# A change to a kernel

A Trainium2 kernel in raw Bass. Each change is traced through the code before it is run; then its result is given, and at the end why.

## The inputs

From the reference program:

~~~python
D_MODEL = 1024
BATCH = 1
SEQ = 512
DEPTH = 2
N_BRANCHES = 4
BRANCH_WIDTH = D_MODEL // 4
HEAD_DIM = 64
N_HEADS = BRANCH_WIDTH // HEAD_DIM
HGRN_CHUNK = 64
IDX_HEADS = 8
IDX_DIM = 32
TOPK_MAX = 256
Q_BLOCK = 128
ROPE_THETA = 10000.0
RWKV_W_LORA = 32
RWKV_A_LORA = 32
RWKV_V_LORA = 32
RWKV_G_LORA = 64
RWKV_COLS = 3 * BRANCH_WIDTH + RWKV_W_LORA + RWKV_A_LORA + RWKV_G_LORA
D_FF = 4 * D_MODEL
NORM_EPS = 1e-6
RWKV_GN_EPS = 64e-5
MASK_VALUE = -1e30
COL_SIZES = (
    BRANCH_WIDTH, BRANCH_WIDTH, BRANCH_WIDTH, BRANCH_WIDTH,
    BRANCH_WIDTH, BRANCH_WIDTH, BRANCH_WIDTH,
    IDX_HEADS * IDX_DIM, IDX_DIM, IDX_HEADS,
    RWKV_COLS,
    BRANCH_WIDTH, BRANCH_WIDTH, BRANCH_WIDTH, N_HEADS,
    N_BRANCHES * D_MODEL,
)
IN_COLS = sum(COL_SIZES)
kernel_name = 'hybrid_gated_hgrn2_dsa_rwkv7_fox'
F32 = jnp.float32
_drawn_inputs = setup_inputs
def setup_inputs(seed: int = 0) -> dict:
    key = jax.random.key(seed)
    ks = jax.random.split(key, 32)
    W = BRANCH_WIDTH
    def nrm(k, shape, scale):
        return scale * jax.random.normal(k, shape, F32)
    def gain(k, n):
        return 1.0 + nrm(k, (DEPTH, n), 0.02)
    return {
        'x': nrm(ks[0], (BATCH, SEQ, D_MODEL), 1.0),
        'norm_mix_pre': gain(ks[1], D_MODEL),
        'norm_mix_post': gain(ks[2], D_MODEL),
        'norm_mlp_pre': gain(ks[3], D_MODEL),
        'norm_mlp_post': gain(ks[4], D_MODEL),
        'w_in': nrm(ks[5], (DEPTH, D_MODEL, IN_COLS), D_MODEL ** -0.5),
        'w_branch': nrm(ks[6], (DEPTH, N_BRANCHES, W, D_MODEL), W ** -0.5),
        'w_out': nrm(ks[7], (DEPTH, D_MODEL, D_MODEL), D_MODEL ** -0.5),
        'hgrn_lb_logits': nrm(ks[8], (DEPTH, W), 1.0),
        'hgrn_norm_w': gain(ks[9], HEAD_DIM),
        'fox_f_bias': 2.0 + nrm(ks[10], (DEPTH, N_HEADS), 0.5),
        'rwkv_mu': jax.random.uniform(ks[11], (DEPTH, RWKV_COLS), F32),
        'rwkv_w0': -3.0 + nrm(ks[12], (DEPTH, W), 1.0),
        'rwkv_w2': nrm(ks[13], (DEPTH, RWKV_W_LORA, W), 0.5 * RWKV_W_LORA ** -0.5),
        'rwkv_a0': nrm(ks[14], (DEPTH, W), 0.5),
        'rwkv_a2': nrm(ks[15], (DEPTH, RWKV_A_LORA, W), RWKV_A_LORA ** -0.5),
        'rwkv_g2': nrm(ks[16], (DEPTH, RWKV_G_LORA, W), RWKV_G_LORA ** -0.5),
        'rwkv_k_k': 0.85 + nrm(ks[17], (DEPTH, W), 0.05),
        'rwkv_k_a': 1.0 + nrm(ks[18], (DEPTH, W), 0.05),
        'rwkv_r_k': nrm(ks[19], (DEPTH, N_HEADS, HEAD_DIM), 0.1),
        'rwkv_ln_w': gain(ks[20], W),
        'rwkv_ln_b': nrm(ks[21], (DEPTH, W), 0.02),
        'rwkv_v0': nrm(ks[22], (DEPTH - 1, W), 0.5),
        'rwkv_v1': nrm(ks[23], (DEPTH - 1, W, RWKV_V_LORA), W ** -0.5),
        'rwkv_v2': nrm(ks[24], (DEPTH - 1, RWKV_V_LORA, W), RWKV_V_LORA ** -0.5),
        'w_up': nrm(ks[25], (DEPTH, D_MODEL, D_FF), D_MODEL ** -0.5),
        'w_down': nrm(ks[26], (DEPTH, D_FF, D_MODEL), D_FF ** -0.5),
    }
def setup_inputs(seed=0):
    import zlib
    import numpy as np
    out = dict(_drawn_inputs(seed))
    spreads = {}
    factors = {'norm_mlp_pre': 2.72,
     'norm_mlp_post': 2.907,
     'hgrn_norm_w': 13.517,
     'rwkv_ln_w': 19.107,
     'rwkv_ln_b': 18.539,
     'norm_mix_post': 2.749,
     'fox_f_bias': 5.521,
     'rwkv_r_k': 4.058}
    for name, (base, spread) in spreads.items():
        noise = np.random.default_rng([zlib.crc32(name.encode()), seed]).standard_normal(out[name].shape)
        drawn = base * np.exp(spread * noise) if base else spread * noise
        out[name] = jnp.asarray(drawn.astype(out[name].dtype))
    for name, factor in factors.items():
        out[name] = (out[name] * factor).astype(out[name].dtype)
    return out
~~~

## The kernel

This version passes the check below. Parts that the changes do not touch are left out, as marked.

~~~python
import numpy as np
import concourse.bass as bass
from concourse import mybir
from contextlib import ExitStack
LAYERS, T, D = 2, 512, 1024
P = 128
KT = D // P
W = D // 4
HD = 64
H = W // HD
NT = T // P
FT = W // P
IH, IDIM, TOPK = 8, 32, min(256, T // 4)
# ... lines 14 to 40 left out
DENSE = [(name, i) + UNIT[name] for name, i0, i1 in ORDER for i in range(i0, i1)]
MLP0 = len(DENSE)
BANK0 = -MLP0 % 4
INDEX = {(n, i): k for k, (n, i, _, _) in enumerate(DENSE)}
# ... lines 45 to 68 left out
SLOT = [slot_of(c) for c in range(CHUNKS)]
# ... lines 70 to 74 left out
assert all(SLOT[CHUNK_OF[INDEX[(n, 0)]]] < SLOTS - 1 for n in ("ai", "bv", "dv"))
BEFORE = [max((b for b in range(c) if SLOT[b] == SLOT[c]), default=None) for c in range(CHUNKS)]
OUT0 = CHUNK_OF[INDEX[("out", 0)]]
# ... lines 78 to 83 left out
def schedule():
    reach, taken, gated = {}, {}, {}
    at = 0
    def place(key, steps, limit):
        nonlocal at
        at = max(at, min(at + steps, END[INDEX[limit]]))
        reach[key], taken[key], gated[key] = at, at - TAKE_LAG, at - GATE_LAG
    def all_of(key, last):
        nonlocal at
        end = END[INDEX[last]]
        at = max(at, end)
# ... lines 95 to 97 left out
    for lv in range(8):
        place(("a_level", lv), FILL["a_level"][lv], ("cl", 0))
    for c in range(NT + 1):
        place(("a_keys", c), FILL["a_keys"], ("cl", 0))
    for c in range(NT):
        place(("a_chunk", c), FILL["a_chunk"], ("cl", 0))
    for i in range(2):
        place(("a_norm", i), FILL["a_norm"], ("cl", 0))
    all_of("B", ("bv", 1))
    for r in range(7):
        place(("b_rope", r), FILL["b_rope"][r], ("branch0", KT - 1))
    for i in range(3 * IH):
        place(("b_ix", i), FILL["b_ix"], ("branch0", KT - 1))
    for r in range(TOPK // 8):
        place(("b_topk", r), FILL["b_topk"][r // 8] + 2 * (r == TOPK // 8 - 1), ("gate1", 3))
    taken[("b_topk", TOPK // 8 - 1)] = at
    held = at
    for i in range(16):
        for n in range(2):
            place(("b_att", i, n), FILL["b_att"][n][i % 2], ("gate1", 3))
            taken[("b_att", i, n)] = held
    all_of("C", ("gate1", 3))
    place("c_start", FILL["c_start"], ("gate2", 2))
    for i in range(2):
        place(("c_prep", i), FILL["c_prep"][i], ("gate2", 2))
    for g in range(NT // 2):
        for n in range(2):
            place(("c_mask", g, n), FILL["c_mask"][n], ("gate2", 2))
        for lv in range(1, 7):
            for n in range(2):
                place(("c_level", g, lv, n), FILL["c_level"][n], ("gate2", 2))
        for c in (2 * g, 2 * g + 1):
            for i in range(4 - c % 2):
                place(("c_out", c, i), FILL["c_out"][c % 2][i], ("gate2", 2))
    for i in range(2):
        place(("c_norm", i), FILL["c_norm"], ("dv", 1))
    all_of("D", ("gate2", 3))
    for i in range(4):
        place(("d_prep", i), FILL["d_prep"][i], ("gate3", 3))
    taken[("d_prep", 3)] = at
    held = at
    for i in range(16):
        for n in range(2):
            place(("d_att", i, n), FILL["d_att"][n], ("gate3", 3))
            taken[("d_att", i, n)] = held
    all_of("branches", ("branch3", KT - 1))
# ... lines 144 to 150 stand in the diff
PC, _n = {}, 0
for name, n in (("pre", 8), ("post", 8), ("mpre", 8), ("mpost", 8), ("hgw", 1), ("lb0", 2), ("lb1", 2),
                ("foxb", 1), ("mu", 7), ("w0", 2), ("a0", 2), ("kk", 2), ("ka", 2), ("rk", 2), ("lnw", 2),
                ("lnb", 2), ("v0", 2), ("flag", 1)):
    PC[name] = _n
# ... lines 156 to 159 left out
for name, n in (("ones", P), ("eps", 1), ("ident", P), ("blk", P), ("roth", P), ("roti", P), ("rep", P), ("reprot", P),
# ... lines 161 to 165 left out
LEVELS = [2 ** i for i in range(7)]
NM = len(LEVELS) * P + (len(LEVELS) - 1) * HD
def constants():
    c = np.zeros((P, NCON), np.float32)
    i, j = np.arange(P)[:, None], np.arange(P)[None, :]
    put = lambda name, v: c.__setitem__((slice(None), slice(CC[name], CC[name] + v.shape[1])), v)
    put("ident", (i == j) * 1.0)
    put("ones", np.ones((P, P)))
    put("blk", (i // HD == j // HD) * 1.0)
    def rot(dim):
        half, r = dim // 2, j % dim
        return np.where((r < half) & (i == j + half), -1.0, 0.0) + np.where((r >= half) & (i == j - half), 1.0, 0.0)
# ... lines 178 to 191 left out
    m, low = np.zeros((P, len(LEVELS), P), np.float32), np.zeros((P, len(LEVELS) - 1, HD), np.float32)
    for k, n in enumerate(LEVELS):
# ... lines 194 to 208 left out
    def at(self, layer, k):
        return self.handle, layer * self.per_layer + k
    def up(self, times=1):
        self.count += times
        return self.handle, 1
def trunk_kernel(nc, x_in, wproj, wmerge, wrest, par_in, con_in, mask_in, rope_in, out):
# ... lines 215 to 217 left out
    MUL, ADD, SUB = ALU.mult, ALU.add, ALU.subtract
    ctx = ExitStack()
    with ctx:
# ... lines 221 to 230 left out
        def signal(name, per_layer):
            signals.append(Signal(ctx.enter_context(nc.semaphore(name)), name, per_layer))
            return signals[-1]
        x = sb("x", [P, KT, T])
        hn = [sb(f"hn_{n}", [P, KT, T], f32r) for n in ("hi", "lo")]
        y0 = nc.sbuf_base
        y = [sb(f"y_{n}", [P, 2, FT, T], f32r) for n in ("hi", "lo")]
# ... lines 238 to 248 left out
        slab = sb("slab", [P, 20, FT * T])
        assert nc.sbuf_base == slab0 + 20 * FT * T * 4
        wx = [nc.alloc_sbuf_tensor_at(f"wx_{n}", [P, 2, CH], dt, offset=slab0 + i * FT * T * 4)
              for n, dt, i in (("hi", f32r, 4), ("lo", f32r, 6), ("raw", f32, 6))]
        wy = [nc.alloc_sbuf_tensor_at(f"wy_{n}", [P, 2, CH], dt, offset=y0 + i * 2 * FT * T * 4)
              for n, dt, i in (("hi", f32r, 0), ("lo", f32r, 1), ("raw", f32, 1))]
# ... lines 255 to 258 left out
        cum = [nc.alloc_sbuf_tensor_at(f"cum_{n}", [P, T], f32r, offset=slab0 + (4 * FT + i) * T * 4) for i, n in enumerate(("hi", "lo"))]
        xsq = mix
        u = [nc.alloc_sbuf_tensor_at(f"u_{n}", [P, KT, T], f32r, offset=slab0 + (8 + 4 * i) * FT * T * 4)
             for i, n in enumerate(("hi", "lo"))]
# ... lines 263 to 277 left out
        ps = [ctx.enter_context(nc.psum_tensor(f"bank{i}", [P, 512], f32)) for i in range(8)]
        def S(i, half=None):
            v = slab[:, i, :].rearrange("p (t n) -> p t n", t=FT)
            return v if half is None else v[:, half, :]
        def C(name, lo=0, hi=P, n=P):
            return con[lo:hi, CC[name]:CC[name] + n]
        def pcol(name, i=0, lo=0, hi=P):
            return par[lo:hi, PC[name] + i:PC[name] + i + 1]
        def gain_col(name, m):
            return npre[:, m:m + 1] if name == "npre" else pcol(name, m)
        def heads(ap):
            return ap.rearrange("p (h t) -> p h t", t=P)
        def over_heads(ap):
            return ap[:, None, :].to_broadcast([P, H, P])
        def over_pair(ap):
            return ap[:, None, :].to_broadcast([P, 2 * H, P])
        def halves(ap, n, half):
# ... lines 295 to 303 stand in the diff
            m = len(LEVELS) * P + k * HD
            return msk[:, m:m + HD]
        def eyes(n):
            return C("eye2", n=HD)[:, None, :].to_broadcast([P, n, HD])
        def half(i):
            return slab[:, i // 2, (i % 2) * T:(i % 2 + 1) * T]
        c_lt = [half(24), rstd[:, :]]
        c_halves = [half(25), half(26), half(27), half(28), y_f[:, 0, :], half(31)]
        c_turned = half(29)
# ... lines 313 to 364 left out
        a_ln = signal("a_log_gate_ready", 1)
        a_sig = signal("a_sigmoids_ready", 4)
        a_diff = signal("a_decay_exponents_ready", 7)
        a_exp = signal("a_decays_ready", 7)
        a_ops = signal("a_level_operands_ready", 8)
# ... lines 370 to 377 stand in the diff
        a_o_used = signal("a_outputs_taken", NT)
        a_su = signal("a_state_update_ready", NT)
        a_st = signal("a_state_ready", NT + 1)
        a_sq = signal("a_squared", 2)
        a_ss = signal("a_sum_ready", 2)
# ... lines 383 to 390 left out
        b_rope = signal("b_rope_done", 7)
        b_ix = signal("b_index_scores_ready", IH * 3)
# ... lines 393 to 463 left out
        def _(sp):
# ... lines 465 to 487 left out
            for layer in layers():
                def rows(src, per_layer, at, n=1):
                    return src[layer * per_layer + at:layer * per_layer + at + n]
                for c in range(SLOTS + EXTRA, MLP_CHUNK0):
# ... lines 492 to 497 left out
                    elif name == "out":
# ... lines 499 to 503 left out
                        if i == 3:
                            sp.wait_ge(*dense_done.at(layer, INDEX[("branch3", KT - 1)] + 1))
# ... lines 506 to 531 left out
        def _(pe):
# ... lines 533 to 535 left out
            for L in layers():
# ... lines 537 to 559 left out
                def dense(place_):
                    for s_ in range(step[0], REACH[place_]):
# ... lines 562 to 571 left out
                        if kind == "tm":
                            tt = 2 * i + k // 4
                            pair = SLOT[c - i]
# ... lines 575 to 586 left out
                def enter():
                    for n in range(2):
                        for pair in (1 - n, n):
                            if n == 0 and (L or pair == 0):
                                pe.wait_ge(*w_split.at(L, 4 - 2 * pair))
                            for k in range(KT):
# ... lines 593 to 597 left out
                                if pair == 1 - n:
                                    pe.wait_ge(*h_ready.at(L, n * KT + k + 1))
                                for d in (2 * pair, 2 * pair + 1):
# ... lines 601 to 603 left out
                                if (n, pair, k) == (0, 1, 2) and L:
                                    last_half(L - 1)
                                if (n, pair, k) == (1, 1, 3):
                                    pe.wait_ge(*entry_added.at(L, 1))
                                    mm(ps[5][:, :], C("ones"), xsq[:, 0, :]).then_inc(*sumsq.up())
# ... lines 609 to 615 left out
                def half_sum(b, n, first, last, *terms):
                    for k, term in enumerate(terms):
                        ins = mm(ps[b][:, HALF[n]], C("ones"), term[:, HALF[n]], start=first and k == 0, stop=last and k == len(terms) - 1)
                    if last:
                        ins.then_inc(*sumsq.up())
                def attention(which, q, k, v, pt):
                    base = 16 * which
                    def logits(p):
# ... lines 624 to 628 left out
                        for side in range(2):
                            lo = side * HD
                            ins = mm(ps[4 + side][:, 0:n], q[lo:lo + HD, t, b * P:(b + 1) * P], k[lo:lo + HD, t, 0:n],
# ... lines 632 to 637 left out
                    def transposed(i):
# ... lines 639 to 641 left out
                        for j in range(i // H + 1):
                            ins = pe.transpose(ps[6][:, j * P:(j + 1) * P], S(6 + i % 4 // 2, i % 2)[:, j * P:(j + 1) * P],
                                               C("ident"))
# ... lines 645 to 659 left out
                    dense(("d_prep", 2) if which else ("b_topk", TOPK // 8 - 3))
                    logits(1)
                    dense(("d_prep", 3) if which else ("b_topk", TOPK // 8 - 1))
# ... lines 663 to 680 left out
                def lora_out(i_, b):
                    lo = i_ // FT * 32
                    t = i_ % FT
                    mm(ps[b][:, :], lora[lo:lo + 32, t * P:(t + 1) * P], S(15, 0)[lo:lo + 32, :], start=True, stop=True)\
# ... lines 685 to 689 left out
                for tt in range(NT):
                    ins = pe.transpose(ps[7][:, tt * P:(tt + 1) * P], rstd[:, tt * P:(tt + 1) * P], C("ident"))
                ins.then_inc(*rstd_tr.up())
                dense("A")
                pe.wait_ge(*rstd_col.at(L, 1))
                pe.wait_ge(*dve_took.at(L, TAKEN_BY["dve"][INDEX[("aq", 1)]]))
                k_ = S(1)
# ... lines 697 to 731 stand in the diff
                for c in range(NT):
                    pe.wait_ge(*a_st.at(L, c + 1))
                    pe.wait_ge(*a_tr_used.at(L, c + 1))
                    if c:
                        pe.wait_ge(*a_o_used.at(L, c))
                    for t in range(FT):
                        for lo in (0, HD):
                            mm(ps[5][lo:lo + HD, t * P:(t + 1) * P], st[lo:lo + HD, t, :], S(6)[lo:lo + HD, t, c * P:(c + 1) * P],
# ... lines 740 to 746 stand in the diff
                        lo, t = (h % 2) * HD, h // 2
                        ins = mm(ps[6][lo:lo + HD, t * HD:(t + 1) * HD], kh_[:, c, h * HD:(h + 1) * HD],
                                 v_[:, c, h * HD:(h + 1) * HD], start=True, stop=True)
                    ins.then_inc(*a_su.up())
                    dense(("a_chunk", c))
                dense(("a_norm", 0))
                pe.wait_ge(*a_sq.at(L, 2))
                for t in range(FT):
                    mm(ps[4 + t][:, :], C("blk"), S(19, t), start=True, stop=True).then_inc(*a_ss.up())
                dense(("a_norm", 1))
                dense("B")
                pe.wait_ge(*a_var.at(L, 1))
                pe.wait_ge(*act_took.at(L, TAKEN_BY["act"][INDEX[("bs", 0)]]))
                for tt in range(NT):
                    ins = pe.transpose(ps[7][:, tt * P:(tt + 1) * P], small[:, tt * P:(tt + 1) * P], C("ident"))
                ins.then_inc(*b_iwt.up())
                for r, (src, t, con_name) in enumerate(((8, 0, "roth"), (8, 1, "roth"), (9, 0, "roth"), (9, 1, "roth"),
                                                        (11, 0, "roti"), (11, 1, "roti"))):
                    if r >= 2:
                        pe.wait_ge(*b_rope.at(L, r - 1))
                    mm(ps[4 + r % 2][:, :], C(con_name), S(src, t), start=True, stop=True).then_inc(*b_rot.up())
                    dense(("b_rope", r))
                mm(ps[6][:, :], C("rep", 0, IDIM), small[0:IDIM, :], start=True, stop=True).then_inc(*b_rep.up())
                pe.wait_ge(*b_rope.at(L, 5))
                mm(ps[4][:, :], C("reprot", 0, IDIM), small[0:IDIM, :], start=True, stop=True).then_inc(*b_rot.up())
                dense(("b_rope", 6))
                pe.wait_ge(*b_rope.at(L, 7))
                pe.wait_ge(*b_iwc.at(L, 1))
                n_ix = 0
                for b in range(1, NT):
                    for t in range(2):
                        if n_ix:
                            pe.wait_ge(*b_relu.at(L, n_ix))
                        for j in range(4):
                            lo = j * IDIM
                            mm(ps[4 + j][:, 0:(b + 1) * P], S(11)[lo:lo + IDIM, t, b * P:(b + 1) * P],
                               S(0, 1)[lo:lo + IDIM, 0:(b + 1) * P], start=True, stop=True).then_inc(*b_ix.up())
                        n_ix += 4
                        dense(("b_ix", n_ix - 1))
# ... lines 786 to 791 left out
                dense("C")
# ... lines 793 to 807 left out
                for t in range(FT):
                    pe.wait_ge(*c_sq.at(L, t + 1))
                    mm(ps[4 + t][:, :], C("blk"), S(5, t), start=True, stop=True).then_inc(*c_ss.up())
                dense(("c_prep", 0))
                for t in range(FT):
# ... lines 813 to 815 left out
                    mm(ps[6 + t][:, :], C("blk"), S(0, t), start=True, stop=True).then_inc(*c_ss.up())
# ... lines 817 to 819 left out
                for src in (8, 5, 14):
                    for half in range(2):
                        if n_tr >= 4:
                            pe.wait_ge(*(c_trv if n_tr % 2 else c_tru).at(L, 1))
                        for cc in range(2):
                            for t in range(FT):
                                ins = pe.transpose(ps[4 + (n_tr + 2) % 4][:, cc * 256 + t * P:cc * 256 + (t + 1) * P],
                                                   S(src)[:, t, (2 * half + cc) * P:(2 * half + cc + 1) * P], C("ident"))
# ... lines 828 to 834 left out
                def pairwise(c, a_, b_, banks, col0, last=True):
                    cs = slice(c * P, (c + 1) * P)
                    for t in range(FT):
                        for side in range(2):
                            lo = side * HD
                            ins = mm(banks[side][:, col0 + t * P:col0 + (t + 1) * P],
                                     a_[lo:lo + HD, t, cs], b_[lo:lo + HD, t, cs], start=True, stop=True)
                            if last and t == FT - 1:
                                ins.then_inc(*c_m.up())
                for g in range(NT // 2):
# ... lines 845 to 859 left out
                    for e in range(2 * FT):
                        t, c = e % FT, c0 + e // FT
                        for side in range(2):
                            ls = slice(side * HD, (side + 1) * HD)
                            for r in range(2):
                                rs, ts_ = slice(r * HD, (r + 1) * HD), slice(c * P + r * HD, c * P + (r + 1) * HD)
# ... lines 866 to 921 left out
                    for c in (2 * g, 2 * g + 1):
                        cs = slice(c * P, (c + 1) * P)
# ... lines 924 to 943 left out
                        for h in range(H):
                            hs = slice(h * HD, (h + 1) * HD)
# ... lines 946 to 953 left out
                        def pair(t):
# ... lines 955 to 960 left out
                        for t in range(FT):
                            ts_ = slice(t * P, (t + 1) * P)
# ... lines 963 to 967 left out
                        for t in range(FT):
                            ts_ = slice(t * HD, (t + 1) * HD)
# ... lines 970 to 985 left out
                for t in range(FT):
                    mm(ps[4 + t][:, :], C("blk"), S(3, t), start=True, stop=True).then_inc(*c_mean.up())
                dense(("c_norm", 0))
                for t in range(FT):
# ... lines 990 to 992 left out
                    mm(ps[6 + t][:, :], C("blk"), S(5, t), start=True, stop=True).then_inc(*c_var.up())
# ... lines 994 to 1009 left out
                pe.wait_ge(*act_took.at(L, TAKEN_BY["act"][INDEX[("dv", 1)]]))
# ... lines 1011 to 1061 left out
                for n in range(2):
                    for pair in range(2):
                        if n == 0:
                            pe.wait_ge(*w_split.at(L, MLP_CHUNK0 + 2 * pair + 2))
# ... lines 1066 to 1083 left out
                mm(ps[1][:, :], C("ones"), xsq[:, 0, :]).then_inc(*sumsq.up())
# ... lines 1085 to 1100 left out
        def _(act):
# ... lines 1102 to 1134 left out
            for L in layers():
# ... lines 1136 to 1160 left out
                place = [0]
                def gate_free(n, m):
                    g = n * 2 + m // 4 - 1
                    if g >= 0:
                        n_, m_ = g // 2, g % 2 * 4 + m % 4
                        if n_:
                            act.wait_ge(*merged.at(L, (n_ - 1) * KT + m_ + 1))
                        else:
                            act.wait_ge(*product.at(L, TAKEN_BY["dve"][INDEX[("branch0", m_)]]))
# ... lines 1170 to 1196 left out
                def split_to(last):
                    for d in range(split_at[0], last):
                        c = CHUNK_OF[d]
                        if c and (d == FIRST_OF[c] if DENSE[d][2] == "br" else d + 1 == MLP0 or CHUNK_OF[d + 1] > c):
                            hi_part(c + AHEAD)
                    split_at[0] = max(split_at[0], last)
# ... lines 1203 to 1205 left out
                def norm_rstd(total, done, b, cols=slice(0, T), **bias):
# ... lines 1207 to 1210 left out
                def attention(which, pt):
# ... lines 1212 to 1226 left out
                    take(("d_prep", 2) if which else ("b_topk", TOPK // 8 - 2))
                    exps(2)
                    exps(3)
                    take(("d_prep", 3) if which else ("b_topk", TOPK // 8 - 1))
# ... lines 1231 to 1257 left out
                def attn_out(which, b):
                    act.wait_ge(*at_pv.at(L, which * NT + b + 1))
                    if b == 0 and which:
                        act.wait_ge(*dense_done.at(L, INDEX[("branch1", KT - 1)] + 1))
# ... lines 1262 to 1269 left out
                split_to(INDEX[("aq", 0)] + 1)
                norm_rstd(1, 1, 5, bias=C("eps", n=1))
                act.wait_ge(*lb_in.at(L, 1))
                fn(col[:, 7, 0:4], col[:, 6, 0:4], ACT.Exp).then_inc(*lb_exp.up())
                split_to(INDEX[("aq", 1)] + 1)
                take_steps(END[INDEX[("aq", 0)]])
                split_to(INDEX[("ag", 0)] + 1)
# ... lines 1277 to 1286 left out
                E = [slab[:, i, :] for i in (5, 18)]
                act.wait_ge(*a_diff.at(L, 1))
                fn(E[0], E[0], ACT.Exp).then_inc(*a_exp.up())
                for m in range(1, 3):
                    norm_hi(m)
                split_to(INDEX[("ag", 1)] + 1)
                act.wait_ge(*a_diff.at(L, 2))
                fn(E[1], E[1], ACT.Exp).then_inc(*a_exp.up())
                for m in range(3, 5):
                    norm_hi(m)
# ... lines 1297 to 1306 stand in the diff
                    if lv == 3:
                        act.wait_ge(*a_kd.at(L, 1))
                        fn(slab[:, 6, :], slab[:, 2, :], ACT.Exp)
                        fn(slab[:, 19, :], slab[:, 19, :], ACT.Exp).then_inc(*a_kde.up())
                act.wait_ge(*a_ops.at(L, 8))
                act.dma_start(slab[:, 1:3, :].rearrange("p a n -> p (a n)"), rope_in).then_inc(rope_in_.handle, 16)
                rope_in_.count += 16
                kh_ = slab[:, 7, :].rearrange("p (c n) -> p c n", c=NT)
                for c in range(NT):
                    act.wait_ge(*a_tr.at(L, c + 1))
                    fn(kh_[:, c, :], ps[4][:, 0:256], ACT.Copy).then_inc(*a_tr_used.up())
                    take(("a_keys", c + 1))
                for c in range(NT):
# ... lines 1320 to 1322 left out
                    take(("a_chunk", c))
# ... lines 1324 to 1326 left out
                take(("a_norm", 0))
# ... lines 1328 to 1332 left out
                take(("b_rope", 0))
# ... lines 1334 to 1336 left out
                for r in range(1, 7):
                    take(("b_rope", r))
                n_ix = 0
                for b in range(1, NT):
                    for j in range(IH):
                        n = (b + 1) * P
                        act.wait_ge(*b_ix.at(L, n_ix + 1))
# ... lines 1344 to 1347 left out
                        take(("b_ix", n_ix - 1))
                take(("b_topk", TOPK // 8 - 3))
# ... lines 1350 to 1357 left out
                take("C")
# ... lines 1359 to 1369 left out
                split_to(INDEX[("gate1", 4)] + 1)
# ... lines 1371 to 1386 left out
                for c in range(NT):
# ... lines 1388 to 1390 left out
                    for k_ in range(11) if c % 2 == 0 else ():
                        act.wait_ge(*c_xx.at(L, 11 * g + k_ + 1))
                        lv = k_ // 2 + 1
                        n = LEVELS[lv]
                        if k_ == 10:
                            ins = fn(heads(XT_)[0:HD, :, HD:P], ps[6][0:HD, :].rearrange("p (h n) -> p h n", h=2 * H), ACT.Copy)
                        elif k_ % 2 == 0:
                            rs = slice(0, P if lv < 5 else HD)
                            ins = fn(halves(X_[rs, :], n, 0), packed(ps[5][rs, 0:256], n), ACT.Copy)
                        elif lv == 1:
                            ins = fn(c_turned, ps[6][:, :], ACT.Copy)
                        elif lv == 5:
                            for r in range(2):
                                rs = slice(r * HD, (r + 1) * HD)
                                ins = fn(heads(XT_)[rs, :, rs], packed(ps[6][rs, :], HD), ACT.Copy)
# ... lines 1406 to 1436 left out
                fn(s5, s5, ACT.Ln, bias=C("ones", SM_F, SM_F + H, 1)).then_inc(*d_ln.up())
# ... lines 1438 to 1555 left out
        def _(pool):
            pool.memset(v1st[:, :, :], 0.0).then_inc(cleared, 1)
            for L in layers():
                def lo_pieces(s_):
                    for n in range(4):
                        cs = slice(n * W, (n + 1) * W)
# ... lines 1562 to 1606 left out
        def _(dve):
# ... lines 1608 to 1613 left out
            for i, (n, k0, k1) in enumerate(X_PARTS):
# ... lines 1615 to 1620 left out
                for at in ((0, 1), (2, 3), (), ())[i]:
                    c = ENTRY[at]
                    lo, raw, hi = wchunk(1, SLOT[c]), wload(SLOT[c]), wchunk(0, SLOT[c]).bitcast(f32)
                    start = 0
                    if i == 0:
                        dve.wait_ge(first_half_hi, at + 1)
                        tt(lo[:, 0:T], raw[:, 0:T], hi[:, 0:T], SUB).then_inc(first_half_split, 1)
                        start = T
                    dve.wait_ge(w_hi_done.handle, at + 1)
                    tt(lo[:, start:CH], raw[:, start:CH], hi[:, start:CH], SUB).then_inc(w_split.handle, 1)
            dve.wait_ge(once, ONCE)
            dve.tensor_copy(ident_r, C("ident"))
            dve.tensor_copy(cneg_r, C("cneg"))
            dve.tensor_copy(sel_r, C("sel", n=H)).then_inc(tables_rounded, 1)
# ... lines 1635 to 1637 left out
            for L in layers():
# ... lines 1639 to 1647 left out
                def residual_enter(done, src, gain, part, split_gain, first, n, between={}, enter=True):
# ... lines 1649 to 1657 left out
                    def lo(m):
# ... lines 1659 to 1661 left out
                    for m in range(KT + 2):
# ... lines 1663 to 1668 left out
                        if m > 1 and enter:
                            lo(m - 2)
                def split(src, hi, lo, sig):
                    link(dve.tensor_copy(hi, src))
                    tt(lo, src, hi.bitcast(f32), SUB).then_inc(*sig.up())
                place = [0]
                def gated(place_):
                    gated_to(GATED_TO[place_])
                def gated_to(steps):
                    while place[0] < MLP0 and END[place[0]] <= steps:
                        d = place[0]
                        name, m, kind, _ = DENSE[d]
                        if kind == "br":
                            n, g_ = int(name[-1]), tmp[:, m % 4, :]
                            dve.wait_ge(*dense_done.at(L, d + 1))
                            dve.wait_ge(*act_took.at(L, TAKEN_BY["act"][INDEX[(f"gate{n}", m)]]))
# ... lines 1685 to 1687 left out
                        place[0] += 1
# ... lines 1689 to 1695 left out
                def blocks(ap, n):
                    return ap.rearrange("p (b two n) -> p b two n", two=2, n=n)
                def taken_raw(name, i):
                    d = INDEX[(name, i)]
# ... lines 1700 to 1730 left out
                ins.then_inc(*a_prep.up())
                for t in range(FT):
                    ins = ts(S(1, t), S(1, t), lb[:, 1, t:t + 1], None, MUL)
                ins.then_inc(*a_ops.up())
                link(dve.memset(st[:, :, :], 0.0), a_st)
                taken_raw("aq", 1)
# ... lines 1737 to 1743 stand in the diff
                    beta = bb[:, :, 0, n - 1:n].to_broadcast([P, nb, n])
                    tt(ee[:, :, 0, :], beta, bb[:, :, 0, :], SUB)
                    tt(ee[:, :, 1, :], bb[:, :, 1, :], beta, SUB).then_inc(*a_diff.up())
                def decayed(lv):
                    n = LEVELS[lv]
                    dve.wait_ge(*a_exp.at(L, lv + 1))
                    ee = blocks(E[lv % 2], n)
                    tt(ee[:, :, 0, :], ee[:, :, 0, :], blocks(k_, n)[:, :, 0, :], MUL)
# ... lines 1752 to 1757 left out
                exponents(LEVELS[0])
# ... lines 1759 to 1761 left out
                decayed(0)
                exponents(LEVELS[1])
                for m in (3, 4):
                    norm_raw(m)
                    norm_lo(m - 1)
# ... lines 1767 to 1790 stand in the diff
                        dve.wait_ge(*a_sig.at(L, 4))
                        link(tt(slab[:, 3, :], slab[:, 3, :], slab[:, 19, :], MUL))
                        tt(slab[:, 19, :].rearrange("p (b n) -> p b n", n=P), bc[:, :, P - 1:P].to_broadcast([P, FT * NT, P]), bc, SUB)\
                            .then_inc(*a_kd.up())
                    elif lv == 4:
# ... lines 1796 to 1798 left out
                    elif lv == 5:
                        tt(slab[:, 19, :], slab[:, 19, :], k_, MUL).then_inc(*a_kops.up())
# ... lines 1801 to 1815 left out
                dve.wait_ge(*act_took.at(L, TAKEN_BY["act"][INDEX[("bv", 1)]]))
                dve.wait_ge(*rope_in_.at(L, 16))
                r_ = 0
                for src, cs in ((S(8), 1), (S(9), 1), (S(11), 2)):
                    for t in range(FT):
                        dve.wait_ge(*b_rot.at(L, r_ + 1))
                        link(tt(S(0, 0), ps[4 + r_ % 2][:, :], S(cs, 1), MUL))
                        link(tt(src[:, t, :], src[:, t, :], S(cs, 0), MUL))
                        link(tt(src[:, t, :], src[:, t, :], S(0, 0), ADD), b_rope)
                        gated(("b_rope", r_))
# ... lines 1826 to 1830 left out
                link(tt(S(0, 1), S(0, 1), S(0, 0), ADD), b_rope)
# ... lines 1832 to 1835 left out
                for b in range(1, NT):
                    n = (b + 1) * P
                    sc = scores(b)
                    for j in range(IH):
# ... lines 1840 to 1847 left out
                        gated(("b_ix", n_ix - 1))
                    link(tt(sc[:, b * P:n], sc[:, b * P:n], C("cneg"), ADD))
# ... lines 1850 to 1854 left out
                def softmax(which, bias, around, between=()):
                    base = 16 * which
                    def out_lo(b):
                        dve.wait_ge(*y_hi.at(L, which * NT + b + 1))
                        tb = slice(b * P, (b + 1) * P)
# ... lines 1860 to 1881 left out
                    for p in range(8):
# ... lines 1883 to 1892 left out
                        if p < len(between):
                            if p == 0:
                                dve.wait_ge(*act_took.at(L, TAKEN_BY["act"][INDEX[("cl", 0)]]))
# ... lines 1896 to 1976 left out
                dve.wait_ge(*dense_done.at(L, INDEX[("branch0", KT - 1)] + 1))
                dve.tensor_copy(packed(X_, HD), eyes(2 * H))
                dve.tensor_copy(heads(XT_), over_pair(C("ident")))
# ... lines 1980 to 1982 left out
                def mask_pairs(pairs, side, bank_, name):
                    pair = pairs.rearrange("p (m t two n) -> p m t two n", m=2, two=2, n=P)
                    mask = C(name)[:, None, None, :].to_broadcast([P, 2, FT, P])
                    tt(pair[:, :, :, side, :], bank_[:, :].rearrange("p (m t n) -> p m t n", m=2, n=P), mask, MUL).then_inc(*c_mu.up())
                def mask_one(into, side, bank_, col0, name):
                    mask = C(name)[:, None, :].to_broadcast([P, FT, P])
                    tt(by_parity(into, side), bank_[:, col0:col0 + 256].rearrange("p (t n) -> p t n", n=P), mask, MUL).then_inc(*c_mu.up())
                for g in range(NT // 2):
# ... lines 1991 to 2000 left out
                    for side in range(2):
                        dve.wait_ge(*c_m.at(L, 12 * g + side + 7))
                        carry_wait()
                        dve.copy_predicated(by_parity(X_, side, HD), lower_level(0)[:, None, :].to_broadcast([P, 2 * FT, HD]),
                                            packed(ps[6 + side][:, 0:256], HD)).then_inc(*c_mu.up())
# ... lines 2006 to 2010 left out
                    for lv in range(1, 7):
# ... lines 2012 to 2014 left out
                        else:
# ... lines 2016 to 2018 left out
                            dve.copy_predicated(halves(c_pps[lv % 2], n, 0).rearrange("p (h b) n -> p h b n", h=2 * H), mask,
                                                packed(ps[4][:, 0:256], n).rearrange("p (h b) n -> p h b n", h=2 * H)).then_inc(*c_ppu.up())
# ... lines 2021 to 2028 left out
                            dve.tensor_copy(heads(XT_), over_pair(C("ident")))
# ... lines 2030 to 2066 left out
                dve.wait_ge(*dense_done.at(L, INDEX[("branch0", KT - 1)] + 1))
# ... lines 2068 to 2166 left out
def pack_weights(inputs):
# ... lines 2168 to 2172 left out
    for l in range(LAYERS):
# ... lines 2174 to 2182 left out
        for n in range(4):
            for i in range(KT):
                cs = slice(P * i, P * (i + 1))
# ... lines 2186 to 2232 left out
~~~

## The check

Each version is built for the chip and then run in the instruction-level simulator with its race detector on. The run must end, and the outputs must be finite and agree with the reference within bounds. A version can fail by a data race, a semaphore race, a deadlock, NaN or inf, wrong values, a read of memory that it has not written, or a refusal by the build. The simulator fills memory that was never written with NaN and refuses most reads of bytes that still belong to an earlier tile.

## Change 1, to the kernel above

~~~diff
--- before.py
+++ after.py
@@ -144,7 +144,7 @@
     all_of("rest", ("out", KT - 1))
     return reach, taken, gated
 TAKE_LAG, GATE_LAG = 4, 2
-FILL = {"a_level": (8, 8, 8, 8, 8, 8, 8, 8), "a_keys": 2, "a_chunk": 2, "a_norm": 4, "b_rope": (8, 4, 4, 3, 3, 3, 3), "b_ix": 1, "b_topk": (5, 6),
+FILL = {"a_level": (8, 7, 10, 8, 8, 8, 8, 7), "a_keys": 2, "a_chunk": 2, "a_norm": 4, "b_rope": (8, 4, 4, 3, 3, 3, 3), "b_ix": 1, "b_topk": (5, 6),
         "b_att": ((1, 1), (1, 0)), "c_start": 4, "c_prep": (16, 13), "c_mask": (2, 3), "c_level": (2, 2), "c_out": ((1, 1, 2, 2), (1, 1, 0)), "c_norm": 4,
         "d_prep": (20, 10, 5, 5), "d_att": (1, 1)}
 REACH, TAKEN_TO, GATED_TO = schedule()
@@ -295,9 +295,9 @@
             return ap.rearrange("p (b two n) -> p b two n", two=2, n=n)[:, :, half, :]
         def packed(ap, n):
             return ap.rearrange("p (b n) -> p b n", n=n)
-        def level_half(k, n):
+        def level_half(k, n, nh):
             v = halves(msk[:, k * P:(k + 1) * P], n, 1)
-            return v[:, None, :, :].to_broadcast([P, H, P // (2 * n), n])
+            return v[:, None, :, :].to_broadcast([P, nh, P // (2 * n), n])
         def level(k):
             return over_heads(msk[:, k * P:(k + 1) * P])
         def lower_level(k):
@@ -370,8 +370,8 @@
         a_kd = signal("a_key_exponents_ready", 1)
         a_kde = signal("a_key_decays_ready", 1)
         a_kops = signal("a_chunk_operands_ready", 1)
-        a_sc = signal("a_scores_ready", 8 * NT)
-        a_sc_used = signal("a_scores_taken", 8 * NT)
+        a_sc = signal("a_scores_ready", NT + 7 * 2)
+        a_sc_used = signal("a_scores_taken", NT + 7 * 2)
         a_tr = signal("a_keys_transposed", 4)
         a_tr_used = signal("a_keys_taken", 4)
         a_o = signal("a_outputs_ready", NT)
@@ -697,35 +697,39 @@
                 for lv in range(8):
                     dense(("a_level", lv))
                     pe.wait_ge(*a_ops.at(L, lv + 1))
-                    for pair in (0, 2):
-                        if lv:
-                            pe.wait_ge(*a_sc_used.at(L, (lv - 1) * NT + pair + 2))
-                        for i in range(4):
-                            c, t = pair + i // 2, i % 2
-                            cs = slice(c * P, (c + 1) * P)
-                            for b in (pair, pair + 1):
-                                lo = (b % 2) * HD
+                    n, E = LEVELS[lv - 1], S((5, 18)[(lv - 1) % 2])
+                    if lv:
+                        pe.wait_ge(*a_sc_used.at(L, NT + 2 * max(0, lv - 2)))
+                    for i in range(2 * NT):
+                        c, t = i // 2, i % 2
+                        for side in range(2):
+                            hs, bank_ = slice(side * HD, (side + 1) * HD), ps[4 + (2 * (i // NT) if lv == 0 else lv % 2 * 2) + side]
+                            for r in range(1 if lv == 7 else 2):
+                                rs, ts_ = slice(r * HD, (r + 1) * HD), slice(c * P + r * HD, c * P + (r + 1) * HD)
                                 if lv == 0:
-                                    ins = mm(ps[4 + b][:, i * P:(i + 1) * P], k_[lo:lo + HD, t, cs], S(0)[lo:lo + HD, t, cs],
+                                    ins = mm(bank_[rs, i % NT * P:(i % NT + 1) * P], k_[hs, t, ts_], S(0)[hs, t, c * P:(c + 1) * P],
+                                             start=True, stop=True)
+                                elif lv < 7:
+                                    m = i * HD + r * HD // 2
+                                    ins = mm(packed(bank_[rs, m:m + HD // 2], n), E[hs, t, ts_], halves(E[hs, t, ts_], n, 1),
                                              start=True, stop=True)
                                 else:
-                                    n, E = LEVELS[lv - 1], S((5, 18)[(lv - 1) % 2])
-                                    ins = mm(packed(ps[4 + b][:, i * HD:(i + 1) * HD], n), E[lo:lo + HD, t, cs],
-                                             halves(E[lo:lo + HD, t, cs], n, 1), start=True, stop=True)
-                                if i == 3:
-                                    ins.then_inc(*a_sc.up())
+                                    ins = mm(bank_[rs, i * HD:(i + 1) * HD], E[hs, t, ts_], E[hs, t, c * P + HD:(c + 1) * P],
+                                             start=True, stop=True)
+                            if i == 2 * NT - 1 or lv == 0 and i == NT - 1:
+                                ins.then_inc(*a_sc.up())
                 dense(("a_keys", 0))
                 pe.wait_ge(*a_kops.at(L, 1))
                 for c in range(NT):
                     if c == 0:
-                        pe.wait_ge(*a_sc_used.at(L, 8 * NT))
+                        pe.wait_ge(*a_sc_used.at(L, NT + 7 * 2))
                     else:
                         pe.wait_ge(*a_tr_used.at(L, c))
                     for t in range(FT):
                         ins = pe.transpose(ps[4][:, t * P:(t + 1) * P], S(19)[:, t, c * P:(c + 1) * P], C("ident"))
                     ins.then_inc(*a_tr.up())
                     dense(("a_keys", c + 1))
-                AT = [slab[:, 16 + c // 2, (c % 2) * T:(c % 2 + 1) * T] for c in range(NT)]
+                AT = [slab[:, 16 + side, :].rearrange("p (e n) -> p e n", n=P) for side in range(2)]
                 v_ = slab[:, 4, :].rearrange("p (c n) -> p c n", c=NT)
                 kh_ = slab[:, 7, :].rearrange("p (c n) -> p c n", c=NT)
                 pe.wait_ge(*act_took.at(L, TAKEN_BY["act"][INDEX[("ai", 1)]]))
@@ -740,7 +744,7 @@
                                start=t == 0, stop=False)
                     for h in range(H):
                         lo, t = (h % 2) * HD, h // 2
-                        at_ = AT[2 * (c // 2) + h % 2][:, (c % 2 * 2 + t) * P:(c % 2 * 2 + t + 1) * P]
+                        at_ = AT[h % 2][:, 2 * c + t, :]
                         ins = mm(ps[5][lo:lo + HD, t * P:(t + 1) * P], v_[:, c, h * HD:(h + 1) * HD], at_, start=False, stop=t == FT - 1)
                     ins.then_inc(*a_o.up())
                     for h in range(H):
@@ -1297,10 +1301,12 @@
                 take_steps(END[INDEX[("ag", 1)]])
                 for m in range(5, KT):
                     norm_hi(m)
+                split_to(INDEX[("ai", 0)] + 1)
                 take("A")
                 take(("a_level", 0))
                 for lv in range(1, 8):
                     if 1 < lv < 7:
+                        split_to(place[0] + 1)
                         act.wait_ge(*a_diff.at(L, lv + 1))
                         fn(E[lv % 2], E[lv % 2], ACT.Exp).then_inc(*a_exp.up())
                     take(("a_level", lv))
@@ -1737,7 +1743,7 @@
                 norm_raw(0)
                 b_, q_, k_ = (slab[:, i, :] for i in (2, 0, 1))
                 E = [slab[:, i, :] for i in (5, 18)]
-                AT = [slab[:, 16 + c // 2, (c % 2) * T:(c % 2 + 1) * T] for c in range(NT)]
+                AT = [slab[:, 16 + side, :].rearrange("p (e n) -> p e n", n=P) for side in range(2)]
                 def exponents(n):
                     bb, ee = blocks(b_, n), blocks(E[LEVELS.index(n) % 2], n)
                     nb = FT * T // (2 * n)
@@ -1767,24 +1773,30 @@
                 taken_raw("ag", 1)
                 norm_raw(5)
                 norm_lo(4)
-                for c in range(NT):
-                    dve.wait_ge(*a_sc.at(L, c + 1))
-                    tt(heads(AT[c]), heads(ps[4 + c][:, :]), over_heads(C("ident")), MUL).then_inc(*a_sc_used.up())
                 for m in (6, 7):
                     norm_raw(m)
                     norm_lo(m - 1)
                 norm_lo(KT - 1)
+                for half in range(2):
+                    for side in range(2):
+                        dve.wait_ge(*a_sc.at(L, 2 * half + side + 1))
+                        tt(AT[side][:, half * NT:(half + 1) * NT, :], heads(ps[4 + 2 * half + side][:, :]), over_heads(C("ident")), MUL)\
+                            .then_inc(*a_sc_used.up())
                 bc = b_.rearrange("p (b n) -> p b n", n=P)
                 for lv in range(1, 8):
                     if lv < 7:
                         decayed(lv)
-                    for c in range(NT):
-                        dve.wait_ge(*a_sc.at(L, lv * NT + c + 1))
+                    n_ = LEVELS[lv - 1]
+                    for side in range(2):
+                        dve.wait_ge(*a_sc.at(L, NT + 2 * (lv - 1) + side + 1))
                         carry_wait()
-                        n_ = LEVELS[lv - 1]
-                        dve.copy_predicated(halves(AT[c], n_, 1).rearrange("p (h b) n -> p h b n", h=H),
-                                            level_half(lv - 1, n_), packed(ps[4 + c][:, 0:256], n_)
-                                            .rearrange("p (h b) n -> p h b n", h=H)).then_inc(*a_sc_used.up())
+                        bank_ = ps[4 + lv % 2 * 2 + side]
+                        if lv == 7:
+                            dve.tensor_copy(AT[side][0:HD, :, HD:P], packed(bank_[0:HD, :], HD)).then_inc(*a_sc_used.up())
+                        else:
+                            dve.copy_predicated(AT[side].rearrange("p e (b two n) -> p e b two n", two=2, n=n_)[:, :, :, 1, :],
+                                                level_half(lv - 1, n_, 2 * NT), packed(bank_[:, :], n_).rearrange("p (e b) n -> p e b n", e=2 * NT))\
+                                .then_inc(*a_sc_used.up())
                     if lv < 6:
                         exponents(LEVELS[lv + 1])
                     if lv == 1:
~~~

### Trace

1. Hunks, in order.
- `FILL["a_level"]` becomes (8, 7, 10, 8, 8, 8, 8, 7): dense steps per level.
- `level_half(k, n, nh)` takes its broadcast count as an argument.
- `a_sc` and `a_sc_used` shrink from 32 to `NT + 7 * 2` = 18 per layer.
- PE score loop: banks 4 to 7 are now per side (head parity), the keys are cut into two 64-row groups, and waits and increments change. The `a_keys` wait and `AT` (slabs 16, 17) follow.
- PE output matmul reads `AT[h % 2][:, 2 * c + t, :]`.
- ACT gains `split_to(INDEX[("ai", 0)] + 1)` and `split_to(place[0] + 1)`.
- DVE `AT` is re-viewed, the diagonal multiply moves behind the norm work, and the level copies go from four to two. Level 7 becomes a plain `tensor_copy`.

2. FILL. Both sums are 64. Relative reaches are 8, 15, 25, 33, 41, 49, 57, 64, against the former multiples of 8. Take limits (minus 4) are 4, 11, 21, 29, 37, 45, 53, 60, against 4, 12, 20, 28, 36, 44, 52, 60. If units end at multiples of 8 from the base, both lists take the same units after each level. The unit lengths are in omitted lines, so this is conditional. REACH, TAKEN_TO and GATED_TO all come from the one `schedule()`, so the engines stay consistent.

3. Increment counts. At level 0, `i == 3` and `i == 7` increment for both sides, giving 1 (bank 4), 2 (bank 5), 3 (bank 6), 4 (bank 7). DVE waits `2 * half + side + 1` and reads `ps[4 + 2 * half + side]`: the same order. At level 1 PE gives 5 and 6, and DVE waits `NT + 0 + side + 1` = 5 and 6. At level 7 they are 17 and 18. The used counts also end at 18, which the first key transpose awaits.

4. Does PE overwrite a bank still being read? Odd levels use banks 6 and 7, even ones 4 and 5. Level 1 waits 4, all diagonal reads. Level 2 also waits 4 and writes 4 and 5, last read at level 0. Level 3 waits 6, after both level-1 reads of 6 and 7. Level 4 waits 8. Level 7 waits `NT + 2 * 5` = 14, after level 5. Each is exact. A side-0 read begins while PE may still write side 1, which is another bank. The two row tiles (`hs`) never share a bank, as the Trainium skill's PSUM page requires.

5. Shapes at level 0. lhsT is `k_[hs, t, ts_]`, 64 by 64; rhs is 64 by 128; the output is 64 rows by 128 columns. Four units and two row groups fill all 512 columns and 128 rows of each bank. For i = 5, c = 2 and t = 1, columns 128:256 of bank 6 or 7. DVE puts them into `AT[side][:, 5, :]`, and the consumer's index 2*2+1 = 5 agrees. Head h = 2t + side agrees with its `lo` and `t`.

6. Levels 1 to 6. The output is `bank_[rs, m:m + 32]`, m = i*64 + r*32. For n = 32, halves of 64 columns give one block of 32; for n = 1, 32 blocks of one. Packed columns therefore enumerate the upper halves of the first 64 queries, then the second 64, as `AT[side]...[:, :, :, 1, :]` does. Destination, mask and source are all [128, 8, 64/n, n].

7. DVE reads the whole bank, though rows 0:64 at columns m+32 onward are not written at this level. Could that be NaN? Level 0 wrote every byte of all four banks with finite products, so stale finite values stand there. `start=True` clears bits and not data by the PSUM page. The missing quadrants pair keys and queries from different 64-halves, outside any 2n block with n ≤ 32. The mask builder is partly omitted, but that is the level's meaning. No stale value is selected.

8. Level 7. Only r = 0 runs: lhsT is the first 64 keys, rhs the second 64 queries. It fills rows 0:64, columns i*64 to i*64+64, all 512 columns. The copy to `AT[side][0:HD, :, HD:P]` is [64, 8, 64] on both sides. This quadrant is wholly lower key against later query, so a mask would be all true. Rows 64:128 at columns 0:64 stay zero from the diagonal multiply.

9. E buffers. `exponents(LEVELS[lv + 1])` rewrites the buffer that PE level lv reads. DVE has by then waited both side counts of that level, the last at 4 + 2*lv, so all its matmuls are complete. Closed for lv 1, 3 and 5.

10. AT writes on one engine. Formerly PE waited on the previous level's copies before producing the next scores. Now PE level 2 waits only 4, so the a_sc wait no longer orders the level-1 copy before the level-2 copy. Another path: `exponents` increments a_diff after the level-1 copies, ACT returns a_exp, and `decayed(2)` waits for it before the level-2 copies. The same holds through level 6. For level 6 to 7 there is neither `exponents` nor `decayed`; PE's count 14 covers level 5 only. Columns 96:128, rows 0:64 of AT are spanned by both operations. These are two writes on one DVE queue, the older one predicated off there. The Trainium skill's warning concerns a same-engine read after write; it calls this queue strict FIFO. `carry_wait` and lines 1801 on are omitted. The values cannot suffer, since masked positions store nothing; a detector complaint remains possible, not shown.

11. Delayed diagonal reads. DVE now does `norm_lo(KT - 1)` first, needing ACT's `norm_hi(7)`. ACT reaches it after `take_steps(END[INDEX[("ag", 1)]])`; DVE itself already needs ag 1 earlier in `taken_raw("ag", 1)`. PE level 1 needs a_sc_used 4, and nothing printed in that ACT stretch needs PE level 1. No cycle is visible.

12. New `split_to`. It advances by the same `split_at` marker, so each chunk is split once and in order. At level lv, PE can reach `dense(("a_level", lv + 1))` before needing this ACT exponential, since a_ops(lv + 1) comes from the preceding one. That gives at least 15 further dense steps, so a split awaiting the next unit's completion is fed if a unit is about 8 steps. `hi_part` is omitted. At level 2 PE reaches step 25, into a further unit, and the added earlier split supplies it sooner. The first one sits after `norm_hi(7)`, so it does not hold the normalised inputs back.

13. Later readers. `pe.wait_ge(*a_sc_used.at(L, NT + 7 * 2))` puts every AT write before the output matmuls and frees banks 4 to 7 for transposes, outputs and state updates. Per-layer totals match the signal sizes, so layer 1 starts at 18.

14. Weighing. Bank rotation, counts, layouts and masks all close. The riskiest new access is the level-7 copy over AT bytes that the level-6 predicated copy spans; DVE queue order keeps its values right, though no printed semaphore does. Second is the interplay of the new splits with omitted slot waits. No fault follows from the printed lines, so a pass is forecast with that reserve.

Verdict before the run: it passes the check (chance of passing: 72 in 100).

### Result

The version failed with a data race.

~~~text
RaceCondition: Single-core race (core 0)
WRITE(slab) without proper synchronization with prior op WRITE(slab) which is DVE instruction #118, but this WRITE is only synchronized with DVE instructions through #117.
Prior Instruction I-16504 : DVE CopyPredicated out=[dt.float32@slab_set+16416:[[20480, 128], [64, 16], [1, 32]]] in=[dt.uint8@msk_set+672:[[1280, 128], [0, 8], [64, 2], [1, 32]], dt.float32@bank4_set:[[512, 128], [1, 512]]]  update:S[a_scores_taken]++1
Current Instruction I-16510 : DVE TensorCopy out=[dt.float32@slab_set+16448:[[20480, 64], [128, 8], [1, 64]]] in=[dt.float32@bank6_set:[[512, 64], [1, 512]]]  update:S[a_scores_taken]++1
~~~

## Trying a fix

Step 10 found it, but wrongly dismissed it. DVE #118 is the level-6 side-0 predicated copy (bank4, count 15); I-16510 is the level-7 copy (bank6), covered only through PE's wait for 14. A completion wait for 16 on DVE keeps PE's bank rotation.

~~~diff
--- before.py
+++ after.py
@@ -1787,4 +1787,6 @@
                     if lv < 7:
                         decayed(lv)
+                    else:
+                        dve.wait_ge(*a_sc_used.at(L, NT + 2 * 6))
                     n_ = LEVELS[lv - 1]
                     for side in range(2):
~~~

The wait for 16 completes both level-6 copies before either level-7 copy. Its increments come from earlier DVE instructions, so it cannot deadlock, and 17 and 18 are issued after it. Earlier levels keep their order through `a_diff` and `a_exp`. No count or space changes. The remaining risk is a second fault behind this one, in the left-out split or slab reuse lines. Chance of passing: 87 in 100.

The patched version passed the check.

The passing run confirms that the missing level-6 to level-7 order was the only fault the check met; the patched version was not run on a chip. The added wait cures it. Side 0's level-7 copy now also waits for side 1's level-6 copy, while PE keeps its wait for 14; raising that to 16 is another place. "Earlier levels" holds for 2 to 6; level 1 is ordered by PE's wait for 4. "Covered only through PE's wait for 14" holds for the copies into `AT`. The message's cover runs to #117, the instruction just before the level-6 copy, and PE's wait for `a_ops` 8 at level 7 would account for that, though the lines of `decayed` that raise `a_ops` are left out.

## Why change 1 failed

Two overlapping writes on DVE's queue need a completion path, although it is one engine's queue: the message shows that rule. Before the change, PE's waits for 26 and 28 supplied it.

On a chip, harm is unlikely (not run): level 6 should mask off the shared elements, by the meaning of its mask, whose builder is partly left out. Another copy lies between; the Trainium skill's VectorE page measured that one intervening op cures a stale same-engine read, a read after a write.

The trace in hindsight. Step 10 had the gap: "PE's count 14 covers level 5 only". It granted that "a detector complaint remains possible", yet the forecast rested on queue order and masked-off elements, as step 14 repeated. That argues about values, whereas the check also fails on unordered accesses.

The printed code gave the hint. The old PE wait, `(lv - 1) * NT + pair + 2`, covers at level 7 the level-6 copies of chunks 0 and 1, then 2 and 3. Every level-7 copy was therefore ordered behind its predecessor on the same `AT[c]`, and the change removed that path.

Step 12 also understates one number. By its own argument PE gets as far as the level-3 dense work, step 33, and not only step 25. That does not affect the result. The patched version passed, so the check met no second fault.

To carry over. When a wait is loosened or removed, as here because scores now alternate between bank pairs, check whether it also ordered other overlapping accesses, such as the consumer's writes to its destination. Do this for the last trip too, where helper calls such as `exponents` and `decayed` drop out.
